# A change to a kernel

A Trainium2 kernel in Tile. Each change is traced through the code before it is run; then its result is given, and at the end why.

## The inputs

From the reference program:

~~~python
D_MODEL = 1024
BATCH = 1
SEQ = 256
DEPTH = 1
HEAD_DIM = 64
MOBA_HEADS = 8
MOBA_WIDTH = MOBA_HEADS * HEAD_DIM
MOBA_BLOCK = 256
MOBA_TOPK = 3
MOBA_Q_CHUNK = 16
DIFF_HEADS = 4
DIFF_QK_DIM = HEAD_DIM
DIFF_V_DIM = 2 * HEAD_DIM
DIFF_WIDTH = DIFF_HEADS * DIFF_V_DIM
MIX_WIDTH = MOBA_WIDTH + DIFF_WIDTH
IN_SPLITS = (MOBA_WIDTH, MOBA_WIDTH, MOBA_WIDTH,
             DIFF_HEADS * 2 * DIFF_QK_DIM, DIFF_HEADS * 2 * DIFF_QK_DIM, DIFF_WIDTH)
IN_COLS = sum(IN_SPLITS)
ATTN_Q_BLOCK = 128
ROPE_THETA = 10000.0
EPS = 1e-6
NEG_INF = -1e30
PEER_HEADS = 8
PEER_NKEYS = 128
PEER_EXPERTS = PEER_NKEYS * PEER_NKEYS
PEER_DK = 256
PEER_HALF = PEER_DK // 2
PEER_TOPK = 16
PEER_TOK_CHUNK = 128
DEPTH_2 = 2
N_HEADS = D_MODEL // HEAD_DIM
BRANCH_WIDTH = N_HEADS * HEAD_DIM
N_MIXERS = 2
DILATED_PAIRS = ((128, 1), (512, 4), (2048, 16))
N_DIL_GROUPS = len(DILATED_PAIRS)
T5_BUCKETS = 32
T5_MAX_DISTANCE = 1024
GRID_W = 64
NA_ROWS = 8
NA_COLS = 16
NA_COL_BLOCK = 16
def setup_inputs(seed=0):
    out = dict(first_inputs(seed))
    for name, value in second_inputs(seed + 1).items():
        if name != "x":
            out[name + "_2"] = value
    return out
def setup_inputs(seed=0):
    import zlib
    import numpy as np
    out = dict(_drawn_inputs(seed))
    spreads = {}
    factors = {'attn_norm': 4.313,
     'q_norm_moba': 8.0,
     'k_norm_moba': 8.0,
     'q_norm_diff': 8.0,
     'k_norm_diff': 8.0,
     'lambda_k1': 10.8,
     'lambda_q2': 8.0,
     'lambda_k2': 8.0,
     'moba_out_gain': 8.0,
     'diff_out_gain': 8.0,
     'ffn_norm': 8.0,
     'norm_gain_2': 8.0,
     'a_q_gain_2': 8.0,
     'a_k_gain_2': 8.0,
     't5_bias_2': 8.0,
     'b_q_gain_2': 8.0,
     'b_k_gain_2': 8.0,
     'b_rpb_2': 7.646}
    for name, (base, spread) in spreads.items():
        noise = np.random.default_rng([zlib.crc32(name.encode()), seed]).standard_normal(out[name].shape)
        drawn = base * np.exp(spread * noise) if base else spread * noise
        out[name] = __import__('jax').numpy.asarray(drawn.astype(out[name].dtype))
    for name, factor in factors.items():
        out[name] = (out[name] * factor).astype(out[name].dtype)
    return out
~~~

## The kernel

This version passes the check below. Parts that the changes do not touch are left out, as marked.

~~~python
import math
from collections import deque
import numpy as np
import concourse.bass as bass
import concourse.tile as tile
from concourse import mybir
F32 = mybir.dt.float32
F32R = mybir.dt.float32r
F16 = mybir.dt.float16
I32 = mybir.dt.int32
U32 = mybir.dt.uint32
AF = mybir.ActivationFunctionType
# ... lines 13 to 16 left out
EPS = 1e-6
# ... lines 18 to 63 left out
class Stream:
# ... lines 65 to 69 left out
        self.after = after
# ... lines 71 to 73 left out
    def loads(self):
        while self.nload < len(self.srcs) and self.nsplit >= 2 * (self.nload - self.nraw + 1):
# ... lines 76 to 95 left out
    def split_lo(self):
        u = self.nsplit
        hi = self.his.pop(u)
# ... lines 99 to 105 left out
    def prime(self, m):
        while self.nsplit < min(2 * len(self.srcs), m):
# ... lines 108 to 110 left out
    def get(self, u):
        n = 2 * len(self.srcs)
        self.prime(u + self.ahead)
        while self.nhi < min(n, u + self.ahead + 1):
            self.split_hi()
        return self.units.pop(u)
class Kernel:
    def __init__(self, tc, A, out, dbg=None):
        self.tc, self.nc, self.A, self.out, self.dbg = tc, tc.nc, A, out, dbg or {}
# ... lines 120 to 122 left out
        self.sched = {}
# ... lines 124 to 127 left out
    def bank(self, tag):
        return self.ps.tile([P, 512], F32, name=self.nm(tag), tag=tag)
# ... lines 130 to 136 left out
    def later(self, fn, delay=0, cost=1.0):
        self.bg.append((self.u + delay, cost, fn))
    def run_bg(self, budget):
        self.credit = min(self.credit + budget, max(3.0, budget))
        while self.bg and self.bg[0][0] <= self.u and self.credit >= self.bg[0][1]:
            _, c, fn = self.bg.popleft()
            fn()
            self.credit -= c
# ... lines 145 to 156 stand in the diff
        self.credit = 0.0
    def mm3(self, o, lh, ll, rh, rl, start, stop):
        nc = self.nc
# ... lines 160 to 173 stand in the diff
        r = pool.tile([P, 2], F32, name=self.nm("rx"), tag="rx" + tag)
        t = pool.tile([P, 2], F32, name=self.nm("rt"), tag="rt" + tag)
        if sq is None:
# ... lines 177 to 183 stand in the diff
        nc = self.nc
        for kk in range(4):
            pt = self.bank("s")
            for j in range(2):
                k = 2 * kk + j
                for t in range(2):
# ... lines 190 to 206 left out
    def project(self, hi, lo, ring, evac):
        banks = (self.bank(ring()), self.bank(ring()))
        for q in range(4):
            wh, wl = self.stream.get(self.u)
            for t, b in enumerate(banks):
                for kk in range(2):
                    k = 2 * q + kk
                    self.mm3(
                        b,
                        hi[:, k, t * 128 : t * 128 + 128],
                        lo[:, k, t * 128 : t * 128 + 128],
                        wh[:, kk * 512 : kk * 512 + 512],
                        wl[:, kk * 512 : kk * 512 + 512],
# ... lines 220 to 225 stand in the diff
            self.run_at()
    def out_proj_unit(self, k, yh, yl, banks, i=None):
        i = k if i is None else i
        wh, wl = self.stream.get(self.u)
        for c in range(2):
            for t in range(2):
                self.mm3(
                    banks[2 * t + c],
                    yh[:, k, t * 128 : t * 128 + 128],
                    yl[:, k, t * 128 : t * 128 + 128],
                    wh[:, c * 512 : c * 512 + 512],
                    wl[:, c * 512 : c * 512 + 512],
# ... lines 238 to 243 stand in the diff
            for t in range(2):
                v = x[:, t, c * 512 : c * 512 + 512]
                self.nc.vector.tensor_tensor(v, banks[2 * t + c], v, op=ALU.add)
                if out is not None:
                    eng = self.nc.scalar if t else self.nc.sync
                    eng.dma_start(out[t * P : t * P + P, c * 512 : c * 512 + 512], v)
    def build(self):
        tc, nc, A = self.tc, self.nc, self.A
# ... lines 252 to 286 left out
            self.stream = Stream(nc, raw, wgt, srcs, 3, 3, lambda: [nc.sync.dma_start(self.consts[i], A[f"consts{i}"]) for i in (1, 2)])
            self.block1(x)
            self.peer(x)
            self.layer_a(x)
            self.layer_b(x)
    def block1(self, x):
# ... lines 293 to 301 stand in the diff
            return f"a{ringi[0]}"
        with (
            tc.tile_pool(name="b1", bufs=1) as pl,
            tc.tile_pool(name="b1w", bufs=2) as pw,
            tc.tile_pool(name="b1p", bufs=4) as pp,
        ):
            xg = pl.tile([P, 8, 256], F32, name="xg1")
            xh = pl.tile([P, 8, 256], F32R, name="xh1")
            xl = pl.tile([P, 8, 256], F32R, name="xl1")
            self.make_xT(xg, xh, xl, x, self.small("g_attn"), prime=1)
# ... lines 312 to 318 stand in the diff
                g = self.small(nm_)
                for key, c in cs.items():
                    tab = pl.tile([P, 2, n], F32, name=f"tab_{nm_}_{key}")
                    for t in range(2):
                        nc.gpsimd.tensor_tensor(
                            tab[:, t, :].rearrange("p (m f) -> p m f", f=32),
# ... lines 325 to 328 left out
                    tabs[nm_, key] = tab
# ... lines 330 to 333 left out
            for m in range(2):
                nc.vector.tensor_tensor_reduce(
                    lamt, lv[:, 2 * m, :], lv[:, 2 * m + 1, :], 1.0, 0.0, ALU.mult, ALU.add, lams[:, m : m + 1]
# ... lines 337 to 339 left out
            nc.gpsimd.tensor_scalar(nlam, nlam, -LAMBDA_INIT, None, op0=ALU.add)
            qT = {k: pl.tile([P, 4, 256], F32, name=f"T_{k}") for k in ("mq", "mk", "dq", "dk")}
            V = {k: pl.tile([P, 2, 512], F32, name=f"V_{k}") for k in ("mv", "dv")}
            yh = pl.tile([P, 8, 256], F32R, name="yh1")
            yl = pl.tile([P, 8, 256], F32R, name="yl1")
            RW = {}
            def qk(key, tabn):
# ... lines 347 to 349 left out
                def evac(b0, b1):
                    ss = pw.tile([P, 2, 8], F32, name=self.nm("ss"), tag="ss")
                    rk = pl.tile([P, 2, 8], F32, name="rk_" + key)
                    tm = pw.tile([P, 2, 8], F32, name=self.nm("tm"), tag="tm")
                    mt = []
                    def part(t, b):
# ... lines 356 to 358 left out
                        ms = pw.tile([P, 512], F32, name=self.nm("ms"), tag="ms")
                        for dst, kk in ((mc, "c"), (ms, "s")):
# ... lines 361 to 365 left out
                            )
                        nc.vector.tensor_reduce(ss[:, t, :], sq.rearrange("p (h d) -> p h d", d=64), axis=AX.X, op=ALU.add)
                        mcv = mc.rearrange("p (h two f) -> p h two f", two=2, f=32)
                        msv = ms.rearrange("p (h two f) -> p h two f", two=2, f=32)
                        nc.gpsimd.tensor_tensor(mcv[:, :, 0, :], mcv[:, :, 0, :], msv[:, :, 1, :], op=ALU.subtract)
                        nc.gpsimd.tensor_tensor(mcv[:, :, 1, :], mcv[:, :, 1, :], msv[:, :, 0, :], op=ALU.add)
# ... lines 372 to 378 stand in the diff
                                nc.gpsimd.tensor_scalar(
                                    rk[:, t, :], rk[:, t, :], rx[:, t : t + 1], -0.125, op0=ALU.mult, op1=ALU.mult
                                )
                            else:
                                nc.gpsimd.tensor_scalar(rk[:, t, :], rk[:, t, :], rx[:, t : t + 1], None, op0=ALU.mult)
                                v = mt[t].rearrange("p (h d) -> p h d", d=64)
# ... lines 385 to 387 left out
                        RW[key] = rk
                    def tr(pp2):
                        def f():
                            pt = self.bank("s")
# ... lines 392 to 397 left out
                            nc.scalar.copy(qT[key][:, 2 * pp2 : 2 * pp2 + 2, :].rearrange("p a b -> p (a b)"), pt)
                        return f
                    part(0, b0)
                    self.at(1, lambda: (part(1, b1), norm()))
                    for p2 in (1, 0):
                        self.at(TQ if isq else 5, tr(p2), True)
                return evac
            def vv(key):
                def evac(b0, b1):
                    for t, b in enumerate((b0, b1)):
                        nc.scalar.activation(V[key][:, t, :], b, AF.Copy, scale=rx[:, t : t + 1])
# ... lines 409 to 411 left out
            den = pl.tile([P, 16, 2], F32, name="den1")
# ... lines 413 to 415 left out
            def score(ms):
                for m in ms:
                    kq, kk, i = ("mq", "mk", m) if m < 8 else ("dq", "dk", m - 8)
                    pr, rows = i // 2, slice((i % 2) * 64, (i % 2) * 64 + 64)
                    s = self.bank("s")
# ... lines 421 to 425 left out
                    ):
                        nc.vector.tensor_tensor_reduce(
                            e[:, o], s[:, sl], mk, -1.0, 3.0e38, ALU.add, ALU.min, nmx[:, m, qt : qt + 1]
                        )
                    sts[m] = e
                for m in ms:
# ... lines 432 to 437 stand in the diff
                    for qt, o in enumerate((slice(0, 128), slice(128, 384))):
                        nc.scalar.activation(
                            e[:, o],
                            e[:, o],
                            AF.Exp,
                            bias=bq[:, m, qt : qt + 1],
                            scale=RW[kq][:, qt, i : i + 1],
                            accum_out=den[:, m, qt : qt + 1],
                        )
            PTs = {}
            def comb(m):
                e, e2 = sts[m], sts.pop(m + 1)
                rd = rden[:, m, :]
                nc.vector.reciprocal(rd, den[:, m + 1, :])
                nc.vector.scalar_tensor_tensor(rd, den[:, m, :], nlam, rd, op0=ALU.mult, op1=ALU.mult)
                for qt, o in enumerate((slice(0, 128), slice(128, 384))):
                    nc.vector.scalar_tensor_tensor(
                        e[:, o], e2[:, o], rden[:, m, qt : qt + 1], e[:, o], op0=ALU.mult, op1=ALU.add
                    )
            def transp(m):
                e = sts.pop(m)
                pt = self.bank("t")
# ... lines 460 to 465 left out
            def pv(m, key, i, n, per):
                if i % per == 0:
                    ob[0] = self.bank("o")
                o = ob[0]
                pT = PTs.pop(m)
                c = (i % per) * n
                v = V[key]
# ... lines 473 to 475 left out
                if i % per == per - 1:
                    finish(i // per, key, n, per, o)
            fins = {}
            def finish(blk, key, n, per, o):
                eng = nc.vector if key == "mv" else nc.gpsimd
                os_ = pw.tile([P, 2, per, n], F32, name=self.nm("os"), tag="os", bufs=4)
                sq = pw.tile([P, 512], F32, name=self.nm("sq"), tag="sq")
                ss = pw.tile([P, 2, per], F32, name=self.nm("ss2"), tag="ss2")
# ... lines 484 to 488 left out
                nc.scalar.activation(sq, ov, AF.Square)
                if key == "mv":
                    dv_ = den[:, blk * per : blk * per + per, :]
                else:
                    dv_ = den[:, 8 + 4 * blk : 12 + 4 * blk, :].rearrange("p (h m) q -> p h m q", m=2)[:, :, 0, :]
                nc.vector.reciprocal(rd, dv_.rearrange("p h q -> p q h"))
# ... lines 495 to 501 stand in the diff
                    eng.tensor_scalar(r, r, 1.0 - LAMBDA_INIT, None, op0=ALU.mult)
                k0 = (0 if key == "mv" else 4) + 2 * blk
                gain = self.small("o_moba" if key == "mv" else "o_diff")
# ... lines 505 to 511 stand in the diff
                                pt[:, j * 256 + t * 128 : j * 256 + t * 128 + 128],
                                os_[:, t, :, :].rearrange("p b c -> p (b c)")[:, j * 128 : j * 128 + 128],
                                ident,
                            )
                    for j in range(2):
                        g = gain[:, 2 * blk + j : 2 * blk + j + 1]
                        src = pt[:, j * 256 : j * 256 + 256]
                        nc.scalar.activation(yh[:, k0 + j, :], src, AF.Copy, scale=g)
                        nc.vector.scalar_tensor_tensor(yl[:, k0 + j, :], src, g, yh[:, k0 + j, :], op0=ALU.mult, op1=ALU.subtract)
                fins[key, blk] = (fin0, fin1)
            def proj(evac):
                self.project(xh, xl, ring, evac)
            u0 = self.u
            def plan(u, fn, *args):
                self.at(u0 + u - self.u, lambda: fn(*args))
            def dpv(h):
# ... lines 528 to 547 stand in the diff
                    plan(FM[blk][i], lambda blk=blk, i=i: fins["mv", blk][i]())
            proj(qk("dk", "k_diff"))
            proj(qk("dq", "q_diff"))
            proj(qk("mk", "k_moba"))
# ... lines 552 to 558 stand in the diff
            assert not self.sched
            self.add_residual(x, banks)
        self.dump("x1", x)
    def peer(self, x):
        tc, nc, A = self.tc, self.nc, self.A
        ident = self.const("ident")
        SLOTS, H = 96, 64
        with (
            tc.tile_pool(name="pe", bufs=1) as pl,
            tc.tile_pool(name="pew", bufs=3) as pw,
        ):
            big = pl.tile([P, SLOTS, 256], F32, name="big")
# ... lines 571 to 593 left out
            with tc.tile_pool(name="peq", bufs=1) as pq:
# ... lines 595 to 599 left out
                def normed():
                    rb = big[:, 12, :].rearrange("p (t m) -> p t m", t=2)
                    nc.vector.tensor_copy(rb, rx.unsqueeze(2).to_broadcast([P, 2, P]))
                    pt = self.bank("a0")
# ... lines 604 to 617 left out
                for hp in range(16):
                    if hp % 2 == 0:
                        qb = self.bank("s")
                    wh, wl = self.stream.get(self.u)
# ... lines 622 to 632 left out
                    if hp >= 5 and nrm:
                        nrm.pop(0)()
                    self.run_bg(TB)
            with tc.tile_pool(name="pew2", bufs=2) as pw2:
                def d_pair(j, nxt, budget):
                    hb = self.bank("s")
                    for jj in range(2):
                        wh, wl = self.stream.get(self.u)
                        if jj == 0 and nxt is not None:
# ... lines 642 to 647 left out
                        if jj:
                            sl = j % SLOTS
# ... lines 650 to 654 left out
                def w_split(j):
                    sl = j % SLOTS
# ... lines 657 to 661 left out
                def u_pair(j, nxt, budget):
                    if j not in Ws:
                        w_split(j)
                    gh, gl = Ws.pop(j)
                    for jj in range(2):
                        wh, wl = self.stream.get(self.u)
                        if jj == 0 and nxt is not None:
                            w_split(nxt)
                        for c in range(2):
                            for t in range(2):
                                ts_ = slice(t * P, t * P + P)
                                self.mm3(
                                    banks[2 * t + c],
# ... lines 675 to 684 left out
                def g_tick(half, tb):
                    def f():
# ... lines 687 to 692 left out
                        nc.vector.tensor_tensor(o1, iota4[:, half * H : half * H + H, :], b(i1T, H), op=ALU.is_equal)
# ... lines 694 to 696 left out
                        def mm():
                            if tb % 2 == 0:
                                gp[0] = self.bank("t" if tb % 4 == 0 else "o")
# ... lines 700 to 704 left out
                            if tb % 2:
                                t8 = slice(tb // 2 * 8, tb // 2 * 8 + 8)
                                gv = g.rearrange("p (t j) -> p j t", t=8)
                                for j0, j1, s0 in ((0, 64, 0),) if half == 0 else ((0, 32, 64), (32, 64, 0)):
# ... lines 709 to 712 left out
                def g_ticks(half):
                    pend = []
                    LAG = 2
                    def step(tb):
                        def f():
                            if tb < 64:
                                pend.append(g_tick(half, tb)())
                            if tb >= LAG:
                                pend.pop(0)()
                        return f
                    for tb in range(64 + LAG):
                        self.later(step(tb), 0, 0.87)
# ... lines 725 to 728 left out
                    seq += [("U", j) for j in range(16 * q, 16 * q + 16, 2)]
                    seq += [("D", j) for j in range(96 + 16 * q, 112 + 16 * q, 2)]
                seq += [("U", j) for j in range(32, 128, 2)]
                for i, (kind, j) in enumerate(seq):
                    if (kind, j) == ("D", 64):
                        self.flush()
# ... lines 735 to 741 stand in the diff
                        self.flush()
                    nxt = None
                    if i + 1 < len(seq) and seq[i + 1][0] == "U" and seq[i + 1][1] not in (0, 64):
                        nxt = seq[i + 1][1]
                    if kind == "D":
                        d_pair(j, nxt, TB if j < 64 else GB)
                    else:
                        u_pair(j, nxt, GB)
                self.add_residual(x, banks)
# ... lines 751 to 762 left out
    def scores(self, q, qT, sk, sc, rx, top):
        nc = self.nc
        for t in range(2):
            b = self.bank("t" if t == 0 else "o")
# ... lines 767 to 776 left out
    def select(self, pw, topv, topi, i1T, i2T, ghT, glT, big):
# ... lines 778 to 791 left out
        ei = take(512).bitcast(I32).rearrange("p (a k) -> p a k", k=256)
# ... lines 793 to 798 left out
        def cands():
            off = 0
            for a in list(range(8)) + [8]:
# ... lines 802 to 808 left out
                nc.vector.tensor_tensor(cv[:, :, off : off + n], i0(v), i1(v), op=ALU.add)
                nc.vector.scalar_tensor_tensor(ce[:, :, off : off + n], i0(tif), 128.0, i1(tif), op0=ALU.mult, op1=ALU.add)
# ... lines 811 to 819 left out
        def gates():
# ... lines 821 to 824 left out
            nc.vector.tensor_reduce(gs, bv, axis=AX.X, op=ALU.add)
            nc.vector.reciprocal(gs, gs)
# ... lines 827 to 844 left out
        def red(c):
            nc.vector.tensor_reduce(
                eid[:, 32 * c : 32 * c + 32], eqs.pop(c).rearrange("p (a b) -> p a b", b=NCAND), axis=AX.X, op=ALU.add
            )
        def finish():
# ... lines 850 to 853 left out
            pt, po = self.bank("t"), self.bank("o")
# ... lines 855 to 872 left out
    def layer_a(self, x):
# ... lines 874 to 878 left out
        groups = [
# ... lines 880 to 883 left out
        self.attn_layer(x, "a", view, groups, self.small("g_a"), self.small("a_q"), self.small("a_k"))
    def layer_b(self, x):
# ... lines 886 to 890 left out
        groups = [dict(w=160, k0=(0, 96), bias="bias3")]
        self.attn_layer(x, "b", view, groups, self.small("g_b"), self.small("b_q"), self.small("b_k"))
    def attn_layer(self, x, L, view, groups, gain, gq, gk):
        tc, nc, A = self.tc, self.nc, self.A
        ident = self.const("ident")
        NG = len(groups)
        wmax = max(g["w"] for g in groups)
# ... lines 898 to 901 left out
        with (
            tc.tile_pool(name=L + "1", bufs=1) as pl,
            tc.tile_pool(name=L + "2", bufs=2) as p2,
            tc.tile_pool(name=L + "3", bufs=3) as p3,
            tc.tile_pool(name=L + "4", bufs=4) as p4,
            tc.tile_pool(name=L + "6", bufs=6) as p6,
            tc.tile_pool(name=L + "T", bufs=3 if NG > 1 else 9) as pt_pool,
        ):
# ... lines 910 to 912 left out
            yh = pl.tile([P, 8, 256], F32R, name="yh" + L)
            yl = pl.tile([P, 8, 256], F32R, name="yl" + L)
# ... lines 915 to 918 left out
            rx2 = pl.tile([P, 2], F32, name="rx2p" + L)
            def rows():
                rb = p2.tile([P, 2, P], F32, name="rb" + L, tag="sq")
                nc.vector.tensor_copy(rb, rn.unsqueeze(2).to_broadcast([P, 2, P]))
                pt = self.bank("t")
                for t in range(2):
                    nc.tensor.transpose(pt[:, t * P : t * P + P], rb[:, t, :], ident)
                rp = p2.tile([P, 256], F32, name="rp" + L, tag="sq")
                vs, vd = view(pt[:, 0:256], rp)
                nc.vector.tensor_copy(vd, vs)
                pt = self.bank("o")
                for t in range(2):
# ... lines 931 to 937 stand in the diff
            nc.gpsimd.tensor_scalar(gqk, gqk, 0.125, None, op0=ALU.mult)
            nmx = [pl.tile([P, 16, 2], F32, name=f"nmx{L}{g}") for g in range(NG)]
            den = [pl.tile([P, 16, 2], F32, name=f"den{L}{g}") for g in range(NG)]
            coef = pl.tile([P, 2, 16, 2], F32, name="coef" + L)
            nmm = pl.tile([P, 16, 2], F32, name="nmm" + L)
            tmp = pl.tile([P, 16, 2], F32, name="tmp" + L)
            T = {}
            V = {}
            oacc = [None]
# ... lines 947 to 951 left out
            def qk_evac(g, which, c):
                def evac(b0, b1):
                    ss = p3.tile([P, 2, 8], F32, name=self.nm("ss"), tag="ss")
                    rk = p3.tile([P, 2, 8], F32, name=self.nm("rk"), tag="rk")
                    tm = p3.tile([P, 2, 8], F32, name=self.nm("tm"), tag="tm")
                    rw = []
                    for t, b in enumerate((b0, b1)):
                        sq = p2.tile([P, 512], F32, name=self.nm("sq"), tag="sq")
                        w = p6.tile([P, 512], F32, name=self.nm("rw"), tag="rw")
# ... lines 961 to 967 stand in the diff
                        nc.gpsimd.tensor_scalar(rk[:, t, :], rk[:, t, :], rx[:, t : t + 1], None, op0=ALU.mult)
                        v = rw[t].rearrange("p (h d) -> p h d", d=64)
                        nc.gpsimd.tensor_tensor(v, v, rk[:, t, :].unsqueeze(2).to_broadcast([P, 8, 64]), op=ALU.mult)
                    out = p6.tile([P, 4, 256], F32, name=self.nm("qkT"), tag="qkT")
                    T[g, which, c] = out
                    def tr(pp):
                        def f():
                            pt = self.bank("s")
# ... lines 976 to 987 left out
                    self.at(4, tr(0))
                    self.at(5, tr(1))
                return evac
            def v_evac(g, c):
                def evac(b0, b1):
                    v = p3.tile([P, 2, 512], F32, name=self.nm("V"), tag="V", bufs=3 if NG > 1 else 2)
# ... lines 994 to 996 left out
                    if groups[g]["w"] == 160:
# ... lines 998 to 1001 left out
            def load_bias(n):
                if n >= 8 * NG or n in bias:
                    return
                g, h2 = n // 8, n % 8 * 2
                w = groups[g]["w"]
                t = p3.tile([P, 2, 2 * wmax], F32, name=self.nm("bias"), tag="bias")
                tv = t[:, :, 0 : 2 * w]
                nc.sync.dma_start(tv, A[groups[g]["bias"]][h2 : h2 + 2].rearrange("h p w -> p h w"))
# ... lines 1010 to 1012 left out
            es = {}
            def score(g, hs):
                w, k0, n = groups[g]["w"], groups[g]["k0"], len(hs)
                s = self.bank("s")
# ... lines 1017 to 1037 left out
                for i, h in enumerate(hs):
                    for qt in range(2):
                        c = slice((2 * i + qt) * w, (2 * i + qt + 1) * w)
                        nc.vector.tensor_tensor_reduce(
                            e[:, c],
                            s[:, c],
                            bts[i][:, qt * w : qt * w + w],
                            -1.0,
                            3.0e38,
                            ALU.add,
                            ALU.min,
                            nmx[g][:, h, qt : qt + 1],
                        )
                for i, h in enumerate(hs):
                    for qt in range(2):
                        c = slice((2 * i + qt) * w, (2 * i + qt + 1) * w)
                        nc.scalar.activation(
                            e[:, c],
                            e[:, c],
                            AF.Exp,
                            bias=nmx[g][:, h, qt : qt + 1],
                            scale=-1.0,
                            accum_out=den[g][:, h, qt : qt + 1],
                        )
                es[g, hs[0]] = e
            PT = {}
            def transp(g, hs):
                w = groups[g]["w"]
                e = es.pop((g, hs[0]))
                pt = self.bank("t")
                pT = pt_pool.tile([P, 512], F32, name=self.nm("pT"), tag="pT")
                if w == 256:
                    for kt in range(2):
                        for qt in range(2):
                            nc.tensor.transpose(
# ... lines 1073 to 1091 left out
            def pv(g, h):
                w = groups[g]["w"]
                if h % 4 == 0:
                    ob[g] = self.bank("o")
                o, pT = ob[g], PT.pop((g, h))
# ... lines 1097 to 1111 left out
                        nc.tensor.matmul(oc, pT[:, qt * 128 : qt * 128 + 128], v[:, qt, hs], start=True, stop=True)
                    else:
                        nc.tensor.matmul(oc, pT[:, qt * 128 : qt * 128 + 128], v[:, qt, hs], start=True, stop=False)
                        rest = v[0:32, 1, hs] if qt == 0 else V[g, h // 8, "x"][:, hs]
                        nc.tensor.matmul(oc, pT[0:32, 256 + qt * 128 : 384 + qt * 128], rest, start=False, stop=True)
            def bc(a, blk):
                return a[:, 4 * blk : 4 * blk + 4, :].rearrange("p h q -> p q h").unsqueeze(3).to_broadcast([P, 2, 4, 64])
            def stats(g, blk):
                hs = slice(4 * blk, 4 * blk + 4)
                c0, c1 = coef[:, 0, hs], coef[:, 1, hs]
                if NG == 1:
                    nc.vector.reciprocal(c1, den[0][:, hs])
                    return
                if g == 0:
                    return
                nc.vector.tensor_tensor(nmm[:, hs], nmx[0][:, hs], nmx[g][:, hs], op=ALU.min)
                nc.vector.tensor_tensor(c0, nmm[:, hs], nmx[0][:, hs], op=ALU.subtract)
                nc.vector.tensor_tensor(c1, nmm[:, hs], nmx[g][:, hs], op=ALU.subtract)
                nc.scalar.activation(coef[:, :, hs], coef[:, :, hs], AF.Exp)
            def stats2(g, blk):
                if NG == 1 or g == 0:
                    return
                hs = slice(4 * blk, 4 * blk + 4)
                c0, c1 = coef[:, 0, hs], coef[:, 1, hs]
                nc.vector.tensor_tensor(tmp[:, hs], den[g][:, hs], c1, op=ALU.mult)
                nc.vector.tensor_tensor(den[0][:, hs], den[0][:, hs], c0, op=ALU.mult)
                nc.vector.tensor_copy(nmx[0][:, hs], nmm[:, hs])
                nc.vector.tensor_tensor(den[0][:, hs], den[0][:, hs], tmp[:, hs], op=ALU.add)
                if g == NG - 1:
                    nc.vector.reciprocal(tmp[:, hs], den[0][:, hs])
                    nc.vector.tensor_tensor(c0, c0, tmp[:, hs], op=ALU.mult)
                    nc.vector.tensor_tensor(c1, c1, tmp[:, hs], op=ALU.mult)
            def merge(g, blk):
                o4 = ob[g].rearrange("p (q h d) -> p q h d", q=2, d=64)
                if oacc[0] is None:
                    oacc[0] = pl.tile([P, 2, 16, 64], F32, name="oacc" + L, tag="xgo")
                acc = oacc[0][:, :, 4 * blk : 4 * blk + 4, :]
                if NG == 1:
                    nc.vector.tensor_tensor(acc, o4, bc(coef[:, 1], blk), op=ALU.mult)
                elif g == 0:
                    nc.scalar.copy(acc, o4)
                else:
                    w = p2.tile([P, 2, 4, 64], F32, name=self.nm("w"), tag="w")
                    nc.vector.tensor_tensor(w, o4, bc(coef[:, 1], blk), op=ALU.mult)
                    eng = nc.vector if g == NG - 1 and blk >= 2 else nc.gpsimd
                    eng.tensor_tensor(acc, acc, bc(coef[:, 0], blk), op=ALU.mult)
                    eng.tensor_tensor(acc, acc, w, op=ALU.add)
            def fin(blk):
                w = oacc[0][:, :, 4 * blk : 4 * blk + 4, :]
                nc.vector.tensor_tensor(
                    w,
                    w,
                    gate[:, :, blk * 256 : blk * 256 + 256].rearrange("p q (h d) -> p q h d", d=64),
                    op=ALU.mult,
                )
                pt = self.bank("t")
                for j in range(2):
                    for t in range(2):
                        nc.tensor.transpose(
                            pt[:, j * 256 + t * 128 : j * 256 + t * 128 + 128],
                            w[:, t, 2 * j : 2 * j + 2, :].rearrange("p h d -> p (h d)"),
                            ident,
                        )
                for j in range(2):
                    k = 2 * blk + j
                    dh, src = view(yh[:, k, :], pt[:, j * 256 : j * 256 + 256])
                    dl, _ = view(yl[:, k, :], pt[:, j * 256 : j * 256 + 256])
                    nc.scalar.copy(dh, src)
                    nc.vector.tensor_sub(dl, src, dh)
            def proj(evac):
                self.project(xh, xl, ring, evac)
            def plan(base, fn, *args):
                self.at(base - self.u, lambda: fn(*args))
            def sc(g, hs):
                score(g, hs)
                if hs[-1] % 4 == 3:
                    stats(g, hs[-1] // 4)
            def ph(g, hs):
                for h in hs:
                    pv(g, h)
                if hs[-1] % 4 == 3:
                    merge(g, hs[-1] // 4)
            u0 = self.u
            if NG > 1:
                for g in range(NG):
                    for c in range(2):
                        proj(qk_evac(g, "q", c))
                        proj(qk_evac(g, "k", c))
                        n = 1 if g == 0 else 2
                        if n == 1:
                            hs = [[8 * c + i] for i in range(8)]
                        else:
                            hs = [[8 * c + i, 8 * c + i + 2] for i in (0, 1, 4, 5)]
                        first = self.u + (5 if g == 0 or not (g == NG - 1 and c) else 5)
                        step = 1 if g == 0 or (g == NG - 1 and c) else 2
                        for i, h in enumerate(hs):
                            b = first + i * step
                            plan(b, sc, g, h)
                            plan(b + (2 if step == 1 else 2), transp, g, h)
                            plan(b + 3, ph, g, h)
                            if h[-1] % 4 == 3:
                                plan(b + 1, stats2, g, h[-1] // 4)
                        proj(v_evac(g, c))
            else:
                slot = {8: 25, 9: 25, 10: 26, 11: 27, 12: 28, 13: 29, 14: 30, 15: 31}
                for h in range(16):
                    plan(u0 + 13 + h, sc, 0, [h])
                    plan(u0 + 15 + h, transp, 0, [h])
                    plan(u0 + slot.get(h, 21 + h // 2), ph, 0, [h])
                for c in range(2):
                    proj(qk_evac(0, "q", c))
                    proj(qk_evac(0, "k", c))
                proj(v_evac(0, 0))
                proj(v_evac(0, 1))
            proj(gate_evac(0))
            self.at(2, lambda: fin(0))
# ... lines 1228 to 1234 stand in the diff
            self.out_proj_unit(2, yh, yl, banks)
            fin(3)
            for k in range(3, 8):
                self.out_proj_unit(k, yh, yl, banks)
            self.add_residual(x, banks, self.out if L == "b" else None)
def _rep(v):
    return np.broadcast_to(np.asarray(v, np.float32).reshape(1, -1), (P, np.asarray(v).size))
def _cols(v):
    return np.asarray(v).reshape(-1, P).T
def _consts(i):
    c = [np.zeros((P, n), np.float32) for n in NFIELD]
    def put(name, v):
        part, o, n = FIELDS[name]
# ... lines 1248 to 1282 left out
def _t5_bucket(rel):
    half = T5_BUCKETS // 2
    max_exact = half // 2
    ret = np.where(rel > 0, half, 0)
    n = np.abs(rel)
    nf = np.maximum(n, 1).astype(np.float32)
    large = max_exact + (
        np.log(nf / np.float32(max_exact)) / np.float32(math.log(T5_MAX_DISTANCE / max_exact)) * np.float32(half - max_exact)
    ).astype(np.int32)
    large = np.minimum(large, half - 1)
# ... lines 1293 to 1354 left out
~~~

## The check

Each version is built for the chip and then run in the instruction-level simulator with its race detector on. The run must end, and the outputs must be finite and agree with the reference within bounds. A version can fail by a data race, a semaphore race, a deadlock, NaN or inf, wrong values, a read of memory that it has not written, or a refusal by the build. The simulator fills memory that was never written with NaN and refuses most reads of bytes that still belong to an earlier tile. Tile gives a tile its slot at its first write; tiles of one tag take their slots in the order in which the code first writes them, while other ready work may be reordered; a deadlock over slots is found when the kernel is built.

## Change 1, to the kernel above

~~~diff
--- before.py
+++ after.py
@@ -145,12 +145,13 @@
         if not self.bg:
             self.credit = 0.0
     def at(self, delay, fn, first=False):
-        q = self.sched.setdefault(self.u + delay, [])
+        q = self.sched.setdefault(round(2 * (self.u + delay)), [])
         q.insert(0 if first else len(q), fn)
-    def run_at(self):
-        while self.sched.get(self.u):
-            self.sched[self.u].pop(0)()
-        self.sched.pop(self.u, None)
+    def run_at(self, half=0):
+        k = 2 * self.u + half
+        while self.sched.get(k):
+            self.sched[k].pop(0)()
+        self.sched.pop(k, None)
     def flush(self):
         while self.bg:
             self.bg.popleft()[2]()
@@ -160,14 +161,15 @@
         nc.tensor.matmul(o, lh, rh, start=start, stop=False)
         nc.tensor.matmul(o, lh, rl, start=False, stop=False)
         nc.tensor.matmul(o, ll, rh, start=False, stop=stop)
-    def rsqrt(self, y, v, tmp, eng=None):
+    def rsqrt(self, y, hv, tmp, eng=None):
         eng = eng or self.nc.gpsimd
-        eng.tensor_scalar(y.bitcast(I32), v.bitcast(I32), -0.5, float(0x5F3759DF), op0=ALU.mult, op1=ALU.add)
+        eng.tensor_scalar(
+            y.bitcast(I32), hv.bitcast(I32), -0.5, float(0x5F3759DF - 0x400000 - 0x80000000), op0=ALU.mult, op1=ALU.add
+        )
         for _ in range(3):
             eng.tensor_tensor(tmp, y, y, op=ALU.mult)
-            eng.tensor_tensor(tmp, tmp, v, op=ALU.mult)
-            eng.tensor_scalar(tmp, tmp, -0.5, 1.5, op0=ALU.mult, op1=ALU.add)
-            eng.tensor_tensor(y, y, tmp, op=ALU.mult)
+            eng.tensor_tensor(tmp, tmp, hv, op=ALU.mult)
+            eng.scalar_tensor_tensor(y, tmp, -1.5, y, op0=ALU.add, op1=ALU.mult)
     def row_rstd(self, pool, x, tag, sq=None):
         nc = self.nc
         ss = pool.tile([P, 2], F32, name=self.nm("ss"), tag="ss" + tag)
@@ -177,7 +179,7 @@
             sq = pool.tile([P, 1024], F32, name=self.nm("sq"), tag="sqrow")
         for i in range(2):
             nc.scalar.activation(sq, x[:, i, :], AF.Square, accum_out=ss[:, i : i + 1])
-        nc.gpsimd.tensor_scalar(ss, ss, 1.0 / 1024, EPS, op0=ALU.mult, op1=ALU.add)
+        nc.gpsimd.tensor_scalar(ss, ss, 0.5 / 1024, 0.5 * EPS, op0=ALU.mult, op1=ALU.add)
         self.rsqrt(r, ss, t)
         return r
     def make_xT(self, xg, hi, lo, x, gain, view=None, prime=0):
@@ -220,6 +222,8 @@
                         k == 0,
                         k == 7,
                     )
+                if t == 0:
+                    self.run_at(1)
             self.u += 1
             if q == 3:
                 evac(*banks)
@@ -238,6 +242,8 @@
                     i == 0,
                     i == 7,
                 )
+            if c == 0:
+                self.run_at(1)
         self.u += 1
     def add_residual(self, x, banks, out=None):
         for c in range(2):
@@ -293,9 +299,9 @@
         tc, nc, A = self.tc, self.nc, self.A
         ident = self.const("ident")
         TQ = 3
-        SD, CD, TD = (12, 13, 14, 14, 15, 15, 16, 17), (14, 15, 18, 18), (16, 17, 19, 20)
-        PD, FD = (21, 21, 21, 21), ((22, 23), (23, 24))
-        SM, TM, PM, FM = (20, 21, 22, 23), (22, 23, 24, 25), (25, 25, 26, 26), ((26, 27), (27, 29))
+        SD, CD, TD = (12, 13, 13.5, 14, 14.5, 15, 15.5, 16), (14, 15, 18, 18), (16, 16.5, 19, 20)
+        PD, FD = (21, 21, 21.5, 21.5), ((22, 23), (23, 24))
+        SM, TM, PM, FM = (20, 21, 22, 23), (22, 23, 24, 25), (25.5, 25.5, 26, 26), ((26.5, 27.5), (27, 29))
         ringi = [0]
         def ring():
             ringi[0] = (ringi[0] + 1) % 4
@@ -312,7 +318,7 @@
             rx = self.row_rstd(pl, x, "1")
             rx2 = pl.tile([P, 2], F32, name="rx2")
             nc.gpsimd.tensor_tensor(rx2, rx, rx, op=ALU.mult)
-            nc.gpsimd.tensor_scalar(rx2, rx2, 1.0 / 64, None, op0=ALU.mult)
+            nc.gpsimd.tensor_scalar(rx2, rx2, 0.5 / 64, None, op0=ALU.mult)
             cs = {"c": self.const("cos").rearrange("p (t f) -> p t f", t=2), "s": self.const("sin").rearrange("p (t f) -> p t f", t=2)}
             tabs = {}
             for nm_, n in (("q_moba", 64), ("k_moba", 64), ("q_diff", 128), ("k_diff", 128)):
@@ -372,7 +378,7 @@
                         mt.append(mc)
                     def norm():
                         for t in range(2):
-                            nc.gpsimd.tensor_scalar(ss[:, t, :], ss[:, t, :], rx2[:, t : t + 1], EPS, op0=ALU.mult, op1=ALU.add)
+                            nc.gpsimd.tensor_scalar(ss[:, t, :], ss[:, t, :], rx2[:, t : t + 1], 0.5 * EPS, op0=ALU.mult, op1=ALU.add)
                         self.rsqrt(rk, ss, tm)
                         for t in range(2):
                             if isq:
@@ -432,6 +438,8 @@
                     kq, i = ("mq", m) if m < 8 else ("dq", m - 8)
                     nrq = RW[kq][:, :, i]
                     nc.vector.scalar_tensor_tensor(bq[:, m, :], nmx[:, m, :], -1.0, nrq, op0=ALU.mult, op1=ALU.mult)
+                self.at(0.5, lambda: expo(ms))
+            def expo(ms):
                 for m in ms:
                     kq, i = ("mq", m) if m < 8 else ("dq", m - 8)
                     e = sts[m]
@@ -495,7 +503,7 @@
                 nc.vector.tensor_reduce(ss, sq.rearrange("p (a b c) -> p a b c", a=2, b=per), axis=AX.X, op=ALU.add)
                 eng.tensor_tensor(ss, ss, rd, op=ALU.mult)
                 eng.tensor_tensor(ss, ss, rd, op=ALU.mult)
-                eng.tensor_scalar(ss, ss, 1.0 / n, EPS, op0=ALU.mult, op1=ALU.add)
+                eng.tensor_scalar(ss, ss, 0.5 / n, 0.5 * EPS, op0=ALU.mult, op1=ALU.add)
                 self.rsqrt(r, ss, tm, eng)
                 eng.tensor_tensor(r, r, rd, op=ALU.mult)
                 if key == "dv":
@@ -505,7 +513,7 @@
                 def fin0():
                     nc.vector.tensor_tensor(os_, os_, r.unsqueeze(3).to_broadcast([P, 2, per, n]), op=ALU.mult)
                 def fin1():
-                    pt = self.bank("t")
+                    pt = self.bank("t" if key == "mv" else "o")
                     for j in range(2):
                         for t in range(2):
                             nc.tensor.transpose(
@@ -528,20 +536,21 @@
                 pv(8 + 2 * h, "dv", h, 128, 2)
             def mpv(h):
                 pv(h, "mv", h, 64, 4)
-            for i in range(8):
-                plan(SD[i], score, [8 + i])
-            for i in range(4):
-                plan(SM[i], score, [2 * i, 2 * i + 1])
             for h in range(4):
                 plan(CD[h], comb, 8 + 2 * h)
                 plan(TD[h], transp, 8 + 2 * h)
             for i in range(4):
                 for h in (2 * i, 2 * i + 1):
-                    plan(TM[i], transp, h)
+                    plan(TM[i] + 0.5 * (h % 2), transp, h)
             for h in range(4):
                 plan(PD[h], dpv, h)
                 for g in (2 * h, 2 * h + 1):
                     plan(PM[h], mpv, g)
+            for i in range(8):
+                plan(SD[i], score, [8 + i])
+            for i in range(4):
+                for h in (2 * i, 2 * i + 1):
+                    plan(SM[i] + 0.5 * (h % 2), score, [h])
             for blk in range(2):
                 for i in range(2):
                     plan(FD[blk][i], lambda blk=blk, i=i: fins["dv", blk][i]())
@@ -552,7 +561,7 @@
             proj(qk("mq", "q_moba"))
             proj(vv("dv"))
             proj(vv("mv"))
-            banks = [self.bank(f"a{i}") for i in range(4)]
+            banks = [self.bank(f"a{i}") for i in (1, 3, 2, 0)]
             for i in range(8):
                 self.out_proj_unit((4 + i) % 8, yh, yl, banks, i)
                 self.run_at()
@@ -735,7 +744,7 @@
                         g_ticks(0)
                     if (kind, j) == ("U", 0):
                         self.flush()
-                        banks = [self.bank(f"a{i}") for i in range(4)]
+                        banks = [self.bank(f"a{i}") for i in (1, 3, 2, 0)]
                     if (kind, j) == ("U", 32):
                         g_ticks(1)
                     if (kind, j) == ("U", 64):
@@ -931,7 +940,7 @@
                     nc.tensor.transpose(pt[:, t * P : t * P + P], rp[:, t * P : t * P + P], ident)
                 nc.vector.tensor_copy(rx, pt[:, 0:256].rearrange("p (t m) -> p t m", t=2)[:, :, 0])
                 nc.gpsimd.tensor_tensor(rx2, rx, rx, op=ALU.mult)
-                nc.gpsimd.tensor_scalar(rx2, rx2, 1.0 / 64, None, op0=ALU.mult)
+                nc.gpsimd.tensor_scalar(rx2, rx2, 0.5 / 64, None, op0=ALU.mult)
             self.at(3, rows)
             gqk = pl.tile([P, NG], F32, name="gqk" + L)
             nc.gpsimd.tensor_tensor(gqk, gq, gk, op=ALU.mult)
@@ -961,7 +970,7 @@
                         nc.scalar.copy(w, b)
                         nc.scalar.activation(sq, b, AF.Square)
                         nc.vector.tensor_reduce(ss[:, t, :], sq.rearrange("p (h d) -> p h d", d=64), axis=AX.X, op=ALU.add)
-                        nc.gpsimd.tensor_scalar(ss[:, t, :], ss[:, t, :], rx2[:, t : t + 1], EPS, op0=ALU.mult, op1=ALU.add)
+                        nc.gpsimd.tensor_scalar(ss[:, t, :], ss[:, t, :], rx2[:, t : t + 1], 0.5 * EPS, op0=ALU.mult, op1=ALU.add)
                         rw.append(w)
                     self.rsqrt(rk, ss, tm)
                     for t in range(2):
@@ -1228,7 +1237,7 @@
             self.at(3, lambda: fin(1))
             proj(gate_evac(1))
             assert not self.sched
-            banks = [self.bank(f"a{i}") for i in range(4)]
+            banks = [self.bank(f"a{i}") for i in (1, 3, 2, 0)]
             self.out_proj_unit(0, yh, yl, banks)
             self.out_proj_unit(1, yh, yl, banks)
             fin(2)
~~~

### Trace

1. Hunks in order.
 - `at`/`run_at`: keys of `self.sched` become doubled, with odd keys for half units.
 - `rsqrt`: takes half the variance, has a new seed constant, and uses a fused `scalar_tensor_tensor`.
 - `row_rstd`: scale and EPS are halved.
 - `project` and `out_proj_unit`: a `run_at(1)` in mid unit.
 - Block 1: new SD, TD, PD, PM, FM times, and `+ 0.5 * (h % 2)` on SM and TM; `rx2` and EPS halved; the exps move into `expo`; `finish` halved; `fin1` uses bank "o" for dv; planning order changed; single-head moba scores.
 - Three `banks` lists become tags a1, a3, a2, a0.
 - `attn_layer`: `rx2` and EPS halved.

2. Does every key get run? `round(2 * (self.u + delay))` for whole delays gives 2u, which `run_at()` looks up as `2 * self.u + 0` after `self.u += 1`. Odd keys 2u+1 are looked up inside unit u, after the first half of its matmuls and before the increment. The order is therefore u, u+0.5, u+1. Block 1 has 6 projections of 4 units (0..24) and 8 output units (24..32), and each output unit has `run_at(1)` after `c == 0`. The latest odd plan is 27.5 (key 55 relative to u0), run in unit 27; the latest even one is 29. `assert not self.sched` holds. In `attn_layer` the printed delays are whole numbers, so no odd key arises there.

3. What does `self.at(0.5, lambda: expo(ms))` do when `score` itself runs in a half slot? `self.u` is still the integer, so the key is the one being drained. `pop(0)` has left the list in the dict, `setdefault` returns that same list, and the `while` loop sees the appended entry. `expo` runs in the same slot and nothing is stranded; the final `pop(k, None)` comes only once the list is empty. The lambda captures the parameter `ms` of its own call, and `expo` is bound before any plan runs.

4. Seed arithmetic. With hv = v/2 the bits are bits(v) - 0x800000, so -0.5·bits(hv) = -0.5·bits(v) + 0x400000, which the constant's `- 0x400000` removes. Subtracting 0x80000000 from a positive int32 p gives p - 2^31, whose pattern is p with the sign bit set: y starts as minus the guess. The constant is -0x2108A621. For hv near 1 (0x3F800000) the sum is about -0x40C8A621, inside int32; the extreme, -0x3FC00000 - 0x2108A621, is also above -2^31. fp32 spacing there is 128, against a 2^23 mantissa, so the seed error is negligible.

5. Does the sign come back? Each trip computes t = y²·hv and then (t - 1.5)·y = -(1.5 - hv·y²)·y. Trip 1 turns negative to positive, trip 2 to negative, trip 3 to positive. Three trips end positive, with Newton's value. The fused instruction has `y` as in1 and output, same shape, element by element, and `tmp` as in0. All are small SBUF tiles, so GpSimd's PSUM ban is not touched. Whether GpSimd takes this instruction form is not stated by the Trainium skill; in the printed kernel only `nc.vector` uses it. The operands show no breach, yet the form stays a residual risk.

6. Do all printed callers pass half the variance? `row_rstd`: `0.5 / 1024, 0.5 * EPS`. Block-1 `norm`: rx2 = rx²·0.5/64 with `0.5 * EPS`. `finish`: `0.5 / n, 0.5 * EPS`, after the two multiplies by `rd`. `attn_layer`: rx2 with 0.5/64 and `0.5 * EPS`. These are the four printed `rsqrt` uses. The q sign comes from the untouched `-0.125`. Consistent.

7. Diff-attention order. dk is evacuated at 4 and transposed at 9; dq is evacuated at 8, its `norm` runs at 9 (setting `RW`), its transposes at 11. The first score is at 12, so `qT` and `RW["dq"]` exist. Trace: 12 score 8; 12.5 expo 8; 13 score 9; 13.5 score 10, expo 9, expo 10; 14 comb 8, then score 11. Comb 8 reads `den` of 8 and 9, both written. 14.5: score 12, expo 11; 15: comb 10 (10 and 11 done), score 13. 15.5: score 14; 16: transp 8, score 15; 16.5: transp 10 and expo 15. Combs 12 and 14 are at 18, transposes at 19 and 20. Every `sts.pop` follows its expo.

8. Moba order. mk is transposed at 17; mq has its norm at 17 and transposes at 19. Scores 0..7 run at 20, 20.5, ..., 23.5. Score 6 at 23 has its expo at 23.5; score 7's expo is drained in the same slot. Transposes run at 22, 22.5, ..., 25.5, each two units behind its score. No head is transposed before its exp.

9. Could the `e` slots deadlock? The allocation is in lines left out, so live tiles are compared in code order. Old: at 22, scores 4 and 5 came before transposes 0 and 1, making six live. New peak: at 15.5 tiles 8, 10, 12, 13, 14 are five; at 16 transp 8 frees one before score 15, again five. In moba, heads 0..3 are live, transp 0 precedes score 4 at 22, so four. Demand falls from six to five.

10. The pT tiles: the four dv ones (16, 16.5, 19, 20) are consumed at 21 and 21.5, before transp 0 at 22. For moba, old transposes 6 and 7 came before the first `mpv` at 25: eight live. New: transp 7 at 25.5 is planned before `mpv` 0 at 25.5, so eight again. The demand and relative order are unchanged.

11. `pv` and bank "o". dv: heads 0,1 at 21 fill one bank and `finish` reads it; heads 2,3 at 21.5 the next. `V["dv"]` is evacuated at 20. `fin1` for dv takes "o" at 23 and 24, after those finishes and before moba's first "o" at 25.5. Moba groups 0..3 complete inside 25.5 and 4..7 inside 26, so no other "o" tile falls in the middle of a group. `V["mv"]` comes at 24. The `key` in `fin1` is `finish`'s own parameter.

12. Delayed tiles of `finish`. `os` has `bufs=4` for exactly four blocks. For `r`, the dv finishes at 21 and 21.5 meet fin0 at 22 and 23; the mv finishes at 25.5 and 26 meet fin0 at 26.5 and 27. At most two are live, as before. `fins["mv", 0]` is set at 25.5 before 26.5, and `fins["mv", 1]` at 26 before 27.

13. Are `yh`/`yl` written before the output units read them? Units 24..27 read k = 4..7: chunks 4,5 come at 23 and 6,7 at 24, in `run_at` of the last projection. Unit 28 reads k = 0: fin1 at 27.5 runs in the middle of unit 27. Unit 30 reads k = 2: fin1 at 29 runs after unit 28. The half slot at 27.5 is the tightest and it closes, since `self.u` is 27 when `run_at(1)` is called.

14. Work in mid accumulation. In `project` the hook comes after bank t=0's four-unit group has had this unit's share; in `out_proj_unit` two of the a-banks are open in the first and the last unit, and all four in the units between. The hooked work uses tags "s", "t", "o". The skill's PSUM page says `first_mm` clears bits over the written bank only, so the open groups in a-banks keep their bits.

15. The a-bank permutation. The ring ends dv on a1, a2 and mv on a3, a0. Output c=0 uses banks[0]=a1 and banks[2]=a2, c=1 uses a3 and a0. `add_residual` indexes the same list `2 * t + c`, so the mapping is consistent and each tag appears once. The same permutation in `peer` and `attn_layer` only renames banks.

16. Weighing. No printed line gives a read before its write, a stranded callback, a wrong sign or a larger slot demand. The riskiest new accesses are `yh[:, 0]` at unit 28, closed by the 27.5 slot, and the negative seed, closed by the odd number of trips. What remains open is GpSimd's acceptance of the fused form and the pools in omitted lines. The forecast is that it passes.

Verdict before the run: it passes the check (chance of passing: 84 in 100).

### Result

The version was refused by the build.

~~~text
ValueError: I-158: Engine Pool is invalid for TensorScalarPtr instruction. Must be DVE. A scalar_tensor_tensor runs only on the Vector engine (DVE), and the compiler refuses the program. Use nc.vector.scalar_tensor_tensor
  line 294, in build: self.block1(x)
  line 318, in block1: rx = self.row_rstd(pl, x, "1")
  line 183, in row_rstd: self.rsqrt(r, ss, t)
  line 172, in rsqrt: eng.scalar_tensor_tensor(y, tmp, -1.5, y, op0=ALU.add, op1=ALU.mult)
~~~

## Trying a fix

Step 5 named this as a residual risk. The build refuses `eng.scalar_tensor_tensor(y, tmp, -1.5, y, op0=ALU.add, op1=ALU.mult)`, reached from `row_rstd`, because `eng` defaults to `nc.gpsimd` and I-158 admits only DVE. `finish` passes the same engine for dv. Issuing this step on `nc.vector` mends every caller and keeps the fusion.

~~~diff
--- before.py
+++ after.py
@@ -170,5 +170,5 @@
             eng.tensor_tensor(tmp, y, y, op=ALU.mult)
             eng.tensor_tensor(tmp, tmp, hv, op=ALU.mult)
-            eng.scalar_tensor_tensor(y, tmp, -1.5, y, op0=ALU.add, op1=ALU.mult)
+            self.nc.vector.scalar_tensor_tensor(y, tmp, -1.5, y, op0=ALU.add, op1=ALU.mult)
     def row_rstd(self, pool, x, tag, sq=None):
         nc = self.nc
~~~

The fused form now always runs on the engine that the message demands, and the three sign flips stay. Each Newton trip on Pool now hands `tmp` to Vector and takes `y` back; Tile orders both handovers from the tile accesses, and no tile is added. The remaining risk is a fault that the early refusal hid, in the half-unit schedule or in left-out slot counts; the trace found none. Chance of passing: 87 in 100.

The patched version passed the check.

The run confirms that the build accepts the fused step on `nc.vector` and that the outputs agree, on the check alone, since the patched version was not run on a chip. The patch cures the fault for the check and keeps the fusion. It gives up running the whole Newton loop on one engine: in Pool callers each trip now waits on Vector and back. No other printed line needs mending.

## Why change 1 failed

The rule that decides comes from the message: a `scalar_tensor_tensor` runs only on the Vector engine. Before the change, `rsqrt` issued only `tensor_tensor` and `tensor_scalar` through `eng`, two forms that the passing kernel already gave to Pool, so its default engine was harmless. The calls with `rk, ss, tm` took that default too; of the printed callers only `finish` for "mv" named `nc.vector`.

On a chip. The build refuses this version, so no program exists and nothing reaches a chip.

The trace in hindsight. Step 5 fell short on the engine, while its sign arithmetic holds. It saw that "only `nc.vector` uses it" and wrote "The operands show no breach, yet the form stays a residual risk". It tested operand memory and shape, then let engine legality pass without a closing line. Step 16 carried the same open point into a pass forecast, although the doubt covered most calls of `rsqrt`, the first of them near the start of `block1`.

The printed code gave a strong hint, not proof. `comb`, `cands`, the `bq` line in `score` and the `yl` line in `fin1` all name `nc.vector` for this form, while Pool receives `tensor_scalar` and `tensor_tensor`. Even `finish`, which selects `eng`, used only those two forms through it in its printed lines.

The patched version changes one line and passes with the halved variances, the negative seed, the half-unit schedule and the bank order all in place. That bears out steps 4 to 6 on the arithmetic, and no second fault showed. The slot counts of steps 9 and 10 rest partly on left-out lines; the pass shows that no slot deadlock arose, not each count.

To carry over. When a helper with a default engine swaps two instructions for one fused form, list the engine each caller gives it and check that the form is allowed there. `scalar_tensor_tensor` is refused on Pool, even with small operands in SBUF.
